# A change to a kernel

A Trainium2 kernel in Tile. Each change is traced through the code before it is run; then its result is given, and at the end why.

## The inputs

From the reference program:

~~~python
D_MODEL = 1024
BATCH = 1
SEQ = 512
DEPTH = 1
CTX_LEN = 256
GRID_W = 64
N_MIXERS = 3
CHUNK = 64
Q_BLOCK = 128
EPS = 1e-6
GDN_HEADS = 8
GDN_DK = D_MODEL // GDN_HEADS
GDN_DV = D_MODEL // GDN_HEADS
GDN_CONV = 5
GDN_IN = 2 * GDN_HEADS * GDN_DK + 2 * GDN_HEADS * GDN_DV + 4 * GDN_HEADS
MLSTM_HEADS = 8
MLSTM_DQK = D_MODEL // (2 * MLSTM_HEADS)
MLSTM_DV = D_MODEL // MLSTM_HEADS
MLSTM_IN = 2 * MLSTM_HEADS * MLSTM_DQK + 2 * MLSTM_HEADS * MLSTM_DV + 4 * MLSTM_HEADS
ATTN_HEADS = 8
ATTN_KV_HEADS = 2
ATTN_GROUP = ATTN_HEADS // ATTN_KV_HEADS
ATTN_DH = D_MODEL // ATTN_HEADS
ATTN_IN = (ATTN_HEADS + 2 * ATTN_KV_HEADS) * ATTN_DH
ROPE_THETA = 10000.0
FFN_DIM = ((8 * D_MODEL // 3 + 127) // 128) * 128
FFN_CONV = 3
F32 = jnp.float32
DEPTH_2 = 2
MEM_LEN = 256
MASK_VALUE = -1e30
TINY = 1e-30
A_HEADS = 8
A_NOPE = 64
A_ROPE = 32
A_V = 64
A_Q_RANK = 384
A_KV_RANK = 256
A_QBLOCK = 128
B_HEADS = 8
B_DK = 128
B_DV = 64
B_CHUNK = 16
C_HEADS = 8
C_KV_HEADS = 2
def setup_inputs(seed=0):
    out = dict(first_inputs(seed))
    for name, value in second_inputs(seed + 1).items():
        if name != "x":
            out[name + "_2"] = value
    return out
def setup_inputs(seed=0):
    import zlib
    import numpy as np
    out = dict(_drawn_inputs(seed))
    spreads = {}
    factors = {'c_ctx': 3.87,
     'norm1_g': 5.922,
     'norm2_g': 5.338,
     'ffn_conv_b': 8.0,
     'gdn_norm_g': 8.0,
     'a_gq_2': 8.0,
     'a_gkv_2': 8.0,
     'b_gout_2': 6.671,
     'c_sink_2': 8.0,
     'g_x_2': 8.0,
     'g_mem_2': 8.0,
     'g_ffn_2': 2.676,
     'g_final_2': 2.821}
    for name, (base, spread) in spreads.items():
        noise = np.random.default_rng([zlib.crc32(name.encode()), seed]).standard_normal(out[name].shape)
        drawn = base * np.exp(spread * noise) if base else spread * noise
        out[name] = jnp.asarray(drawn.astype(out[name].dtype))
    for name, factor in factors.items():
        out[name] = (out[name] * factor).astype(out[name].dtype)
    return out
~~~

## The kernel

This version passes the check below. Parts that the changes do not touch are left out, as marked.

~~~python
import math
from contextlib import ExitStack, contextmanager
import numpy as np
import concourse.bass as bass
import concourse.tile as tile
from concourse import mybir
F32 = mybir.dt.float32
F32R = mybir.dt.float32r
BF16 = mybir.dt.bfloat16
I32 = mybir.dt.int32
AF = mybir.ActivationFunctionType
ALU = mybir.AluOpType
AX = mybir.AxisListType
PSUM = bass.MemoryType.PSUM
DRAM = bass.MemoryType.DRAM
P = 128
# ... lines 17 to 21 left out
class Prog:
    WR, WH = 3, 2
    def __init__(self, tc, ctx, ins):
# ... lines 25 to 28 left out
        self.stage = "S"
        self.cnt = {}
        self.cst = ctx.enter_context(tc.tile_pool(name="cst", bufs=1))
        self.wp = ctx.enter_context(tc.tile_pool(name="wp", bufs=2))
        self.dr = ctx.enter_context(tc.tile_pool(name="dr", bufs=1, space=DRAM))
        self.sm = self.sp = None
        self.kc = {}
    def nm(self, s):
        self.n += 1
        return f"{self.stage}_{s}_{self.n}"
    @contextmanager
    def pool(self, name, keep=False):
        with self.tc.tile_pool(name=name, bufs=1) as pool:
            old = self.sm, self.sp
            if keep:
                self.sp = pool
            else:
                self.sm = pool
            yield pool
            self.sm, self.sp = old
    def t(self, tag, bufs, cols=512, dtype=F32, keep=False, pool=None):
        pool = pool or (self.sp if keep else self.sm)
# ... lines 51 to 61 stand in the diff
        t = self.t(tag, bufs, cols, keep=keep, pool=pool)
        self.nc.sync.dma_start(t, src)
        return t
    def pick(self, key, seq):
        i = self.cnt.get(key, 0)
# ... lines 67 to 80 left out
    def split(self, src, tag, bufs, scale=None, n=512, le="v", keep=False, pool=None):
        nc = self.nc
        hi = self.t(tag, bufs, n, F32R, keep, pool)
        lo = self.t(tag, bufs, n, F32R, keep, pool)
        if scale is None:
            self.cast_hi("a", hi, src)
            self.sub_lo(le, lo, src, hi)
        else:
            nc.scalar.activation(hi, src, AF.Identity, scale=scale)
            nc.vector.scalar_tensor_tensor(lo, src, scale, f32(hi), ALU.mult, ALU.subtract)
        return hi, lo
    def wraw(self, src):
        raw = self.wp.tile([P, 1024], F32, tag="wraw", name=self.nm("wr"), bufs=self.WR)[:, :src.shape[-1]]
        self.nc.sync.dma_start(raw, src)
        return raw
    def wload_cols(self, name, b, f0, F):
        raw = self.wraw(self.ins[name][b][:, f0:f0 + F])
        hi = self.wp.tile([P, 1024], F32R, tag="whi", name=self.nm("wh"), bufs=self.WH)[:, :F]
        lo = self.wp.tile([P, 1024], F32R, tag="wlo", name=self.nm("wl"), bufs=self.WH)[:, :F]
# ... lines 100 to 110 left out
        nc.tensor.matmul(ps, wh, xh, start=start, stop=False)
        nc.tensor.matmul(ps, wh, xl, start=False, stop=False)
        nc.tensor.matmul(ps, wl, xh, start=False, stop=stop)
    def gemm_block(self, ps, w, X, C, c0, kt, n=512, k0=0, first=True, last=True):
        wh, wl = w
        for k in range(kt):
            sl = slice(k * C + c0, k * C + c0 + P)
            xh, xl = X[k0 + k]
            self.mm3(ps, (wh[:, sl], wl[:, sl]), (xh[:, :n], xl[:, :n]),
                     first and k == 0, last and k == kt - 1)
    def strip(self, name, b, X, n=512):
        ps = self.ps()[:, :n]
        self.gemm_block(ps, self.wload(name, b, 1024), X, P, 0, 8, n=n)
        return ps
# ... lines 125 to 143 left out
    def load_consts(self):
        nc = self.nc
        nc.scalar.preload_act_table_set("natural_log_exp_and_others")
        self.vec = self.cst.tile([P, self.ins["vec"].shape[1]], F32, tag="vec", name="vec")
        nc.sync.dma_start(self.vec, self.ins["vec"])
        self.cstt = self.cst.tile([P, self.ins["cst"].shape[1]], F32, tag="cstt", name="cstt")
# ... lines 150 to 161 left out
    def rsqrt(self, src, n, y, m, t):
        nc = self.nc
        nc.scalar.activation(y, src, AF.Ln, scale=1.0 / n, bias=self.eps[:y.shape[0]])
# ... lines 165 to 170 left out
    def rsqrt_small(self, src, n, width):
        y, m, t = (self.sp.tile([P, 16], F32, tag="rq" + c, name=self.nm("rq"), bufs=4)[:, :width] for c in "ymt")
        return self.rsqrt(src, n, y, m, t), m
    def square_add(self, acc, x, last=False):
        nc = self.nc
        n = x.shape[-1]
        sq = self.t("sq", 3, keep=True)[:, :n]
        nc.scalar.activation(sq, x, AF.Square)
        if acc is None:
            return sq
        (nc.vector if last else nc.gpsimd).tensor_tensor(sq, acc, sq, ALU.add)
        return sq
    def rstd_rows(self, acc, n, width=512):
        ps = self.ps("a")[:, :width]
        self.nc.tensor.matmul(ps, self.ones, acc, start=True, stop=True)
        y, m, t = (self.t("r" + c, b, keep=True)[:, :width] for c, b in (("y", 2), ("m", 1), ("t", 1)))
        return self.rsqrt(ps, n, y, m, t)
    def rstd_cols(self, acc, n, ntile):
        ps = self.ps("a")[:, :ntile]
# ... lines 190 to 192 left out
    def sigmoid(self, z, a):
        nc = self.nc
        nc.vector.scalar_tensor_tensor(a, z, -1.0, z, ALU.mult, ALU.min)
        nc.scalar.activation(a, a, AF.Exp)
        nc.scalar.activation(a, a, AF.Ln, bias=self.one)
        nc.vector.scalar_tensor_tensor(a, z, 0.0, a, ALU.min, ALU.subtract)
        nc.scalar.activation(a, a, AF.Exp)
        return a
def blocks(w, cols, C, kt=None):
    K = w.shape[0]
    kt = K // 128
    w = w[:, cols].reshape(kt, 128, len(cols) // C, C)
    return np.ascontiguousarray(w.transpose(2, 1, 0, 3).reshape(len(cols) // C, 128, kt * C))
# ... lines 206 to 208 left out
def rows(v):
    v = np.asarray(v).reshape(1, -1)
    return np.broadcast_to(v, (128, v.shape[1]))
# ... lines 212 to 219 left out
def rope_tables():
    half = 16
    inv = (np.float32(10000.0) ** (-np.arange(half, dtype=np.float32) / np.float32(half))).astype(np.float32)
    ang = np.arange(512, dtype=np.float32)[:, None] * inv[None, :]
# ... lines 224 to 228 left out
class Pack:
    def __init__(self):
        self.parts, self.off, self.n = [], {}, 0
    def add(self, name, a):
        a = np.asarray(a)
        if a.shape[0] < 128:
            a = np.concatenate([a, np.zeros((128 - a.shape[0], a.shape[1]), a.dtype)], 0)
        self.off[name] = (self.n, a.shape[1])
        self.parts.append(a)
        self.n += a.shape[1]
# ... lines 239 to 244 left out
def second_constants():
# ... lines 246 to 257 left out
    st = np.ones(512, np.float32)
    st[::16] = 0
    k.add("chunkf", rows(st))
# ... lines 261 to 395 left out
class Box:
    pass
# ... lines 398 to 400 left out
def mem_norm(p, raw, new, tmp):
    nc = p.nc
    p.mem_rk = p.cst.tile([P, 256], F32, tag="mem_rk", name="mem_rk")
    p.mem_rc = p.cst.tile([P, 2], F32, tag="mem_rc", name="mem_rc")
    S = []
    for k in range(0, 8, 2):
        sq = new()
        nc.scalar.activation(sq, pairs(p, raw(), k), AF.Square)
        S += [sq[:, :256], sq[:, 256:]]
    ps = p.ps()
    for k, s in enumerate(S):
        nc.tensor.matmul(ps[:, :256], p.ones, s, start=k == 0, stop=k == 7)
    for t in range(2):
        for k, s in enumerate(S):
            nc.tensor.matmul(ps[:, 256 + t:257 + t], s[:, t * P:t * P + P], p.ones[:, 0:1], start=k == 0, stop=k == 7)
    r = p.rsqrt(ps[:, :258], D, new()[:, :258], tmp(258), tmp(258))
    nc.vector.tensor_copy(p.mem_rk, r[:, :256])
    nc.vector.tensor_copy(p.mem_rc, r[:, 256:])
    p.kd = [[p.dram([P, 512], "kd") for h in range(4)] for l in range(2)]
    p.vd = [[[p.dram([P, 512], "vd") for n in range(2)] for t in range(2)] for l in range(2)]
def mem_split(p, l, raw, new):
    X = []
    for k in range(0, 8, 2):
        r, hi, lo = pairs(p, raw(), k), new(), new()
        for i in range(2):
            c = slice(i * 256, i * 256 + 256)
            g = p.col(f"g_mem{l}")[:, k + i:k + i + 1]
            p.nc.scalar.activation(hi[:, c], r[:, c], AF.Identity, scale=g)
            p.nc.vector.scalar_tensor_tensor(lo[:, c], r[:, c], g, f32(hi[:, c]), MULT, SUB)
            X.append((hi[:, c], lo[:, c]))
    return X
def mem_keys(p, l, X, m, out):
    ps = p.strip(f"x_wk{l}", m, X, n=256)
    p.nc.vector.tensor_tensor(out, ps, p.mem_rk, MULT)
    p.nc.sync.dma_start(p.kd[l][m // 2][:, (m % 2) * 256:(m % 2) * 256 + 256], out)
def mem_values(p, l, X, n, out):
    pst = [p.ps() for _ in range(2)]
    p.rows_gemm(f"x_wv{l}", n * 4, X, pst)
    for t in range(2):
        f = out()
        p.nc.scalar.activation(f, pst[t], AF.Identity, scale=p.mem_rc[:, t:t + 1])
        p.nc.sync.dma_start(p.vd[l][t][n], f)
# ... lines 443 to 448 left out
        ps = p.ps("a")
# ... lines 450 to 461 left out
def lower_bounds(p):
    nc = p.nc
    d, pz, na, sp = (p.cst.tile([P, 16], F32, tag=f"lb_{n}", name=f"lb_{n}") for n in ("d", "pz", "na", "sp"))
# ... lines 465 to 468 left out
    nc.scalar.activation(sp, na, AF.Ln, bias=p.one)
# ... lines 470 to 488 left out
    def __init__(self, p, gain, keep=False):
        self.p, self.gain, self.keep = p, gain, keep
        self.acc = None
        self.X, self.x, self.xd = [], [], []
# ... lines 493 to 511 left out
        p.X = self.X
# ... lines 513 to 515 left out
    ps = p.strip(name, b, p.X)
# ... lines 517 to 527 left out
def mla(p, l, G):
# ... lines 529 to 558 left out
    ps = p.strip(w_in, at["kr"], p.X)
# ... lines 560 to 574 left out
        ps = p.ps()
# ... lines 576 to 584 left out
    for pr in range(4):
        if pr % 2 == 0:
            wq = p.wload(f"w_uq{l}", 2 + pr // 2, 768)
# ... lines 588 to 590 left out
        QK = []
        for hh in range(2):
            h = pr * 2 + hh
            half = slice(hh * 64, hh * 64 + 64)
# ... lines 595 to 604 left out
        for hh in range(2):
            half = slice(hh * 64, hh * 64 + 64)
            qh, ql, kh, kl = QK[hh]
            for q2 in range(2):
                pth = p.t("s4", 4, 1024, F32R).rearrange("p (k q) -> p k q", k=4)
                ptl = p.t("s4", 4, 1024, F32R).rearrange("p (k q) -> p k q", k=4)
                for qi in range(2):
# ... lines 612 to 614 left out
                    sc = p.ps("a")
# ... lines 616 to 635 left out
def window(p, l, G):
# ... lines 637 to 639 left out
    K = p.split(strip_r(p, w_in, at["ck"]), "K", 2)
# ... lines 641 to 646 left out
    for s in range(4):
        qh, ql = p.split(strip_r(p, w_in, at["cq2"] + s), "Q", 8, le="g")
        O = p.ps("o")
        Y = p.t("y", 2)
        for kv in range(2):
            h = s + 4 * kv
            R = slice(kv * 64, kv * 64 + 64)
# ... lines 654 to 656 left out
            E = []
            for qb in range(4):
                k0, k1 = max(qb - 1, 0), min(qb + 2, 4)
                W = (k1 - k0) * P
                qs = slice(qb * P, qb * P + P)
                ks = slice(k0 * P, k1 * P)
                sc = p.ps("a")[:, :W]
# ... lines 664 to 674 left out
            for qb in range(4):
                k0, k1 = max(qb - 1, 0), min(qb + 2, 4)
                W = (k1 - k0) * P
# ... lines 678 to 698 left out
def hgrn(p, l, G):
# ... lines 700 to 710 left out
    O = None
    for h in range(8):
        if h % 2 == 0:
            O = p.ps("o")
# ... lines 715 to 719 left out
        if h % 2 == 1:
            o, sq = p.t("ho", 2), p.t("hsq", 2)
# ... lines 722 to 729 left out
def hgrn_head(p, l, G, h, Vb, O):
# ... lines 731 to 779 left out
    def level(lev, d):
# ... lines 781 to 784 left out
        for i, src in enumerate((qd[d], kend[d])):
            sv = src.rearrange("p (n two m t) -> p n two m t", two=2, m=m, t=16)[:, :, sides[i]]
            xv = XE[:, lev, d].rearrange("p (n two m) -> p n two m", two=2, m=m)[:, :, sides[i]]
            dv = t[:, i * 256:i * 256 + 256].rearrange("p (n m t) -> p n m t", m=m, t=16)
# ... lines 789 to 795 left out
    for d, DD in ((0, Df), (1, Db)):
        lvs = [level(0, d), level(1, d)]
        for t in range(4):
# ... lines 799 to 808 left out
            for lev, h2 in ((0, 32), (1, 64)):
                for g in range(64 // h2):
                    o = g * 2 * h2
                    k0 = (t * P + o) // 2
                    qq, kk = lvs[lev][0][:, k0:k0 + h2], lvs[lev][1][:, k0:k0 + h2]
# ... lines 814 to 821 left out
    bc = lambda a: a.unsqueeze(1).broadcast_to([P, 4, P])
# ... lines 823 to 861 left out
def out_proj(p, name, Y, gain, kt=8, keep=False, cols=False):
    R = Resid(p, gain, keep)
    for m in range(8):
        ps = p.ps()
# ... lines 866 to 872 left out
def cross(p, l):
# ... lines 874 to 876 left out
    for h in range(4):
        kh, kl = p.split(p.load(p.kd[l][h], "kvl", 2), "K", 4, le="g")
        Q = [p.split(strip_r(p, f"x_wq{l}", h * 2 + j), "Q", 6) for j in range(2)]
        pth = p.t("s4", 4, 1024, F32R).rearrange("p (k q) -> p k q", k=2)
        ptl = p.t("s4", 4, 1024, F32R).rearrange("p (k q) -> p k q", k=2)
        for qb in range(4):
            qs = slice(qb * P, qb * P + P)
            sc = p.ps("a")[:, :256]
            for j in range(2):
                c = slice(j * 256, j * 256 + 256)
                p.mm3(sc, (Q[j][0][:, qs], Q[j][1][:, qs]), (kh[:, c], kl[:, c]), j == 0, j == 1)
            negm = p.small([P, 1], "st", 12)
            den = p.small([P, 1], "st", 12)
            nc.vector.tensor_reduce(negm, sc, AX.X, MAX, negate=True)
            nc.vector.tensor_scalar(negm, negm, 1 / 16, None, MULT)
            e = softmax_rows(p, sc, 1 / 16, negm, den, 256)
# ... lines 893 to 899 left out
            nc.vector.tensor_tensor(ptl[:, :, qs], ptv, f32(pth[:, :, qs]), SUB)
        for j in range(2):
# ... lines 902 to 906 left out
            Y.append(p.split(o, "Y", 16))
    return Y
def ffn(p, l):
    nc = p.nc
    U = []
    for m in range(22):
        z1 = strip_r(p, f"f_w13{l}", m * 2, "z", 3)
        z3 = strip_r(p, f"f_w13{l}", m * 2 + 1, "z", 3)
        a = p.sigmoid(z1, p.t("za", 3, keep=True))
        nc.gpsimd.tensor_tensor(z1, z1, z3, MULT)
        nc.vector.tensor_tensor(z1, z1, a, MULT)
        U.append(p.split(z1, "U", 44, le="g"))
    return U
def layer(p, l):
    G = Box()
    G.at = w2cols()[1]
    G.y = {"a": [], "b": [], "c": []}
    G.acc = [None] * 8
    with p.pool(f"hg{l}"):
        p.stage = f"hg{l}"
        hgrn(p, l, G)
    with p.pool(f"mla{l}"):
        p.stage = f"mla{l}"
        mla(p, l, G)
    with p.pool(f"br{l}") as br:
        with p.pool(f"win{l}"):
            p.stage = f"win{l}"
            window(p, l, G)
        with p.pool(f"M{l}"):
            p.stage = f"br{l}"
            for n in "bac":
                M = branch(p, l, G, br, n)
            p.stage = f"wo{l}"
            out_proj(p, f"w_out{l}", M, p.col(f"g_x{l}"))
    with p.pool(f"cr{l}"):
        p.stage = f"cr{l}"
        Y = cross(p, l)
        p.stage = f"xo{l}"
        out_proj(p, f"x_wo{l}", Y, p.col(f"g_ffn{l}"))
    with p.pool(f"ffn{l}"):
        p.stage = f"ffn{l}"
        U = ffn(p, l)
        p.stage = f"f2{l}"
        if l == 0:
            out_proj(p, f"f_w2{l}", U, p.col("g_mix1"), kt=22, cols=True)
        else:
            R = out_proj(p, f"f_w2{l}", U, None, kt=22, keep=True)
            final(p, R)
def final(p, R):
    nc = p.nc
    p.stage = "fin"
    for k in range(8):
        t = R.x[k]
        nc.vector.scalar_tensor_tensor(t, t, p.col("g_final")[:, k:k + 1], p.r, MULT, MULT)
        nc.sync.dma_start(p.out[k * P:(k + 1) * P, :], t)
MULT, ADD, SUB, MAX, MIN = ALU.mult, ALU.add, ALU.subtract, ALU.max, ALU.min
NT = 6
L0 = 258
class Modulation:
    def __init__(self, p, row):
# ... lines 967 to 970 left out
        self.sc = sc = p.small([P, 8, 2], "silc", 1)
        a = p.small([P, 16], "sila", 1)
        for i, (n, row) in enumerate((("c", row), ("c_ctx", rowc))):
            nc.vector.tensor_tensor(sc[:, :, i], p.col(n), p.sigmoid(p.col(n), a[:, 8 * i:8 * i + 8]), MULT)
            for q in range(2):
                ps = p.ps("ab"[i])
                for j in range(4):
                    dg = p.t("dg", 4, P)
                    nc.vector.tensor_scalar(dg, p.ident, sc[:, q * 4 + j, i:i + 1], None, MULT)
                    nc.tensor.matmul(ps[:, j * P:j * P + P], p.ones, dg, start=True, stop=True)
                nc.scalar.copy(row[:, q * 512:q * 512 + 512], ps)
        p.modl = p.cst.tile([P, 48], F32, tag="modl", name="modl")
        p.modc = p.cst.tile([P, 16], F32, tag="modc", name="modc")
    def column(self, j, n, pool=None):
        p = self.p
        for o in range(0, 1024, n):
            t = p.load(p.ins["w_mod"][j][:, o:o + n], "wm", 4 if j < 16 else 2, n, pool=pool)
            for i, dst in enumerate((p.modl, p.modc) if j < 16 else (p.modl,)):
                out = t if i == 1 or j >= 16 else p.t("wmj", 1, n)
                p.nc.vector.tensor_tensor_reduce(out, t, self.rows[i][:, o:o + n], 1.0,
                                                 (dst if o else p.col("b_mod"))[:, j:j + 1], MULT, ADD,
                                                 accum_out=dst[:, j:j + 1])
    def by_tensor(self):
        p, nc = self.p, self.p.nc
        ps = p.ps("o")
        for j in range(7):
            w = p.wraw(p.ins["w_mods"][j])
            for k in range(8):
                nc.tensor.matmul(ps[:, 2 * j:2 * j + 2], w[:, k * P:k * P + P], self.sc[:, k], start=k == 0, stop=k == 7)
        v = ps[:, :14].rearrange("p (j w) -> p j w", w=2)
        for i, dst in enumerate((p.modl, p.modc)):
            nc.vector.tensor_tensor(dst[:, 9:16], v[:, :, i], p.col("b_mod")[:, 9:16], ADD)
def modulated(p, x, r, gain, mod, base, new, pack=1):
    nc = p.nc
    n = r.shape[-1]
    a = p.small([P, 8], "gs8", 2)
    nc.vector.scalar_tensor_tensor(a, mod[:, base + 8:base + 16], 1.0, gain, ADD, MULT)
    X = []
    hs = None
    for k in range(8):
        h = p.t("mh", 4)[:, :n]
        nc.gpsimd.tensor_tensor(h, x[k], r, MULT)
        nc.vector.tensor_scalar(h, h, a[:, k:k + 1], mod[:, base + k:base + k + 1], MULT, ADD)
        if k % pack == 0:
            hs = (new(), new())
# ... lines 1016 to 1019 left out
        X.append((hi, lo))
    return X
def norm_rows(p, x):
# ... lines 1023 to 1025 left out
    return p.rstd_rows(acc, D, x[0].shape[-1])
def tcol(t):
    return t * P if t < 2 else L0 + (t - 2) * P
def gates(p, H, C, gd):
    nc = p.nc
    w = p.wload("gdn_in", 24, 1024)
    pl, pc = p.ps(), p.ps()
    p.gemm_block(pl, w, H, P, 0, 8)
    p.gemm_block(pc[:, :256], w, C, P, 0, 8, n=256)
    bl, bcx = p.t("qT", 2), p.t("qT", 2)
    nc.scalar.copy(bl[:32], pl[:32])
    nc.scalar.copy(bcx[:32, :256], pc[:32, :256])
    pt = p.ps("b")
    for t in range(NT):
        src = bcx[:32, t * P:t * P + P] if t < 2 else bl[:32, (t - 2) * P:(t - 2) * P + P]
        nc.tensor.transpose(pt[:, t * 32:t * 32 + 32], src, p.ident[:32, :32])
    v = pt[:, :NT * 32].rearrange("p (t d k h) -> p t d k h", d=2, k=2, h=8)
    sh = [P, NT, 2, 8]
    new = lambda n, s=sh: gd.pool.tile(s, F32, tag="gt" + n, name="gt" + n, bufs=1)
    beta, x, pz, na = (new(n) for n in ("b", "x", "z", "a"))
# ... lines 1046 to 1048 left out
    nc.vector.tensor_tensor(na, pz, na, SUB)
    nc.scalar.activation(na, na, AF.Exp)
    nc.scalar.activation(na, na, AF.Ln, bias=p.one)
    nc.vector.tensor_tensor(pz, pz, na, SUB)
    nc.scalar.activation(beta, pz, AF.Exp)
    nc.vector.tensor_tensor(x, v[:, :, :, 1, :], four("dt"), ADD)
    nc.vector.tensor_scalar(pz, x, 0.0, None, MAX)
    nc.vector.scalar_tensor_tensor(na, pz, -2.0, x, MULT, ADD)
    nc.scalar.activation(na, na, AF.Exp)
    nc.scalar.activation(na, na, AF.Ln, bias=p.one)
    nc.vector.tensor_tensor(pz, pz, na, ADD)
    ea = new("ea", [P, 16])
    nc.scalar.activation(ea, p.col("a_log"), AF.Exp)
    nc.vector.tensor_scalar(ea, ea, -1.0, None, MULT)
    g = new("g")
    nc.vector.tensor_tensor(g, pz, ea.rearrange("p (d h) -> p d h", d=2).unsqueeze(1).broadcast_to(sh), MULT)
    gd.beta, gd.g = beta, g
    ps = p.ps("a")
# ... lines 1067 to 1072 left out
    ex = new("ex", [P, 4, NT, 2, 8])
    nc.scalar.activation(ex.rearrange("p a t d h -> p (a t d h)"), ps[:, :384], AF.Exp)
    gd.e, gd.dl = ex[:, 0], ex[:, 1]
    gd.al = [ex[:, 2], ex[:, 3]]
    gd.rki = new("rki", [P, NT, 8])
    gd.rq = new("rq", [P, 4, 8])
    gd.rb, gd.kd = new("rb"), new("kd")
def conv_silu(p, strip, pl, pc, tag, bufs):
    nc = p.nc
    wc = lambda k: p.col("convw")[:, k * 24 + strip:k * 24 + strip + 1]
    if pc is not None:
        full = p.t(tag, bufs, L0 + 512)
        segs = [(pl, full[:, L0:L0 + 512], 512), (pc[:, :256], full[:, 0:256], 256)]
        nc.gpsimd.memset(full[:, 256:L0], 0.0)
    else:
        full = p.t(tag, bufs)
        segs = [(pl, full, 512)]
    for src, dst, n in segs:
        nc.scalar.activation(dst, src, AF.Identity, scale=wc(2))
        for k in (0, 1, 3, 4):
# ... lines 1093 to 1099 stand in the diff
    nc.vector.scalar_tensor_tensor(a, full, 0.0, a, MIN, SUB)
    nc.scalar.activation(a, a, AF.Exp)
    nc.gpsimd.tensor_tensor(full, full, a, MULT)
    return full
def head_prep(p, h, H, C, gd, grp):
    nc = p.nc
    hh = h % 2
    def proj(i, ctx):
        w = p.wload("gdn_in", h * 3 + i, 1024)
        pl = p.ps()
        p.gemm_block(pl, w, H, P, 0, 8)
        if not ctx:
            return pl, None
        pc = p.ps()
# ... lines 1114 to 1127 stand in the diff
    nc.vector.tensor_tensor(gd.rki[:, :, h], r, m, MULT)
    nc.vector.tensor_tensor(r, r, r, MULT)
    for d in range(2):
        nc.vector.tensor_tensor(gd.rb[:, :, d, h], r, gd.beta[:, :, d, h], MULT)
        nc.vector.tensor_tensor(gd.kd[:, :, d, h], gd.rb[:, :, d, h], gd.dl[:, :, d, h], MULT)
    for t in range(NT):
# ... lines 1134 to 1156 stand in the diff
            qs = slice(q * 32, q * 32 + 32)
            cs = (q % 2) * 32
            nc.sync.dma_start(grp.dN[d][hh, :, q].rearrange("t j i -> j t i"), six(N)[qs, :, cs:cs + 32])
            if q % 2 == b:
                nc.scalar.copy(grp.NB[qs, hh], six(N)[qs, :, a * 32:a * 32 + 32])
    qk = p.ps("a")
    r, m = lengths(qT, 512, qk[:, 256:], [t * P for t in range(4)])
    nc.vector.tensor_scalar(gd.rq[:, :, h], r, 128.0 ** -0.5, None, MULT)
    for t in range(4):
        for c in range(2):
# ... lines 1167 to 1173 stand in the diff
    def tiles(ps, o, src, t0, n):
        for t in range(n):
            nc.tensor.transpose(ps[:, o + t * P:o + t * P + P], src[:, tcol(t0 + t):tcol(t0 + t) + P], p.ident)
    def scaled(dst, src, t0, n):
        for t in range(n):
            c = slice(t * P, t * P + P)
# ... lines 1180 to 1194 stand in the diff
    scaled(kv[:, 256:], ps[:, 256:], 4, 2)
    keep(grp.dk, kv[:, :256], 4, 2)
    keep(grp.dv, kv[:, 256:], 4, 2)
def new_group(p, gi, pool):
    g = Box()
    g.i = gi
    g.pool = pool
    g.dk, g.dv = p.dram([NT, P, 2, P], "dk"), p.dram([NT, P, 2, P], "dv")
    g.dq, g.dQK = p.dram([P, 2, 512], "dq"), p.dram([P, 2, 4, 2, 64], "dQK")
    g.dN = [p.dram([2, NT, 4, 32, 32], "dN") for d in range(2)]
    g.dR = [[p.dram([2, NT, 4, 32, 32], "dR") for k in range(2)] for d in range(2)]
    g.NB = pool.tile([P, 2, NT, 32], F32, tag="NB", name=f"NB{gi}", bufs=2)
    return g
def inverses(p, grp):
    nc = p.nc
    pool = grp.pool
    n = 112
    rows = (slice(0, 48), slice(64, 112))
    sq = lambda a: a.rearrange("p (j i) -> p j i", j=32)
    X, nb = (p.t(f"i{c}", 1, 1024, pool=pool) for c in "xn")
    nc.gpsimd.memset(nb[32:64], 0.0)
    for d in range(2):
        nc.sync.dma_start(X[rows[d]], grp.dN[d].rearrange("h t q j i -> (h t q) (j i)"))
    nc.scalar.mul(nb[rows[0]], X[rows[0]], -1.0)
    nc.scalar.mul(sq(nb)[rows[1]], sq(X)[rows[1]].rearrange("p j i -> p i j"), -1.0)
    nc.gpsimd.memset(X[:n], 0.0)
    nc.gpsimd.memset(X[:n, ::33], 1.0)
    nv, xv = sq(nb)[:n], sq(X)[:n]
    for k in range(31, 0, -1):
        t = p.t("it", 1, 384, pool=pool)[:n, :k * (32 - k)].rearrange("p (j c) -> p j c", j=k)
# ... lines 1225 to 1231 stand in the diff
    nc.scalar.copy(sq(tr)[rows[1]], sq(X)[rows[1]].rearrange("p j i -> p i j"))
    for d in range(2):
        R_, T_ = (X, tr) if d == 0 else (tr, X)
        nc.sync.dma_start(grp.dR[d][0].rearrange("h t q j i -> (h t q) (j i)"), R_[rows[d]])
        nc.sync.dma_start(grp.dR[d][1].rearrange("h t q j i -> (h t q) (j i)"), T_[rows[d]])
        first = 0 if d == 0 else 1
        for h in range(2):
            nc.gpsimd.memset(grp.R[d][h], 0.0)
            for q in range(4):
                qs = slice(q * 32, q * 32 + 32)
                nc.sync.dma_start(grp.R[d][h][qs, :, qs], grp.dR[d][0][h, :, q].rearrange("t j i -> j t i"))
                if q % 2 == first:
                    nc.sync.dma_start(TB[qs, h], grp.dR[d][1][h, :, q].rearrange("t j i -> j t i"))
    px, pr = p.ps("a"), p.ps("b")
    x = p.t("it", 1, 384, pool=pool)
    each = [(d, h, t, c, c * 64 + (d == 1) * 32, c * 64 + (d == 0) * 32, (h * NT + t) * 32)
            for d in range(2) for h in range(2) for t in range(NT) for c in range(2)]
    for d, h, t, c, rb, ra, o in each:
        nc.tensor.matmul(px[ra:ra + 32, o:o + 32], grp.NB[rb:rb + 32, h, t], TB[rb:rb + 32, h, t], start=True, stop=True)
    nc.scalar.copy(x, px[:, :384])
    for d, h, t, c, rb, ra, o in each:
        nc.tensor.matmul(pr[rb:rb + 32, o:o + 32], x[ra:ra + 32, o:o + 32], grp.R[d][h][ra:ra + 32, t, ra:ra + 32],
                         start=True, stop=True)
    for d in range(2):
        for c in range(2):
            rb, ra = c * 64 + (d == 1) * 32, c * 64 + (d == 0) * 32
# ... lines 1258 to 1267 stand in the diff
    hc = lambda h: slice(h * P, h * P + P)
    half = lambda c: slice(c * 64, c * 64 + 64)
    O, done = {}, {}
    S = [None, None]
    def prepare(step, d):
        s = Box()
# ... lines 1274 to 1290 stand in the diff
            nc.scalar.copy(s.wq[:, :, c, half(c)], pw[:, :, c])
        if t >= 2:
            for c in range(2):
                o = (t - 2) * P + c * 64
                nc.sync.dma_start(s.wq[:, :, c, half(1 - c)], grp.dq[:, :, o:o + 64])
            s.qk = p.load(grp.dQK[:, d, t - 2].rearrange("p h i -> p (h i)"), "sQK", 4, 128, pool=pool)
# ... lines 1297 to 1343 stand in the diff
            nc.vector.tensor_tensor(s.tmp, s.tmp, ps[:, :256], ADD)
            nc.gpsimd.tensor_tensor(o, o, s.tmp, ADD)
            finish(s.t - 2, o)
    def finish(t, o):
        bc = lambda a: a.unsqueeze(2).broadcast_to([P, 2, P])
        nc.gpsimd.tensor_tensor(v3(o), v3(o), bc(gd.rq[:, t, h0:h0 + 2]), MULT)
        ss = p.small([P, 2], "oss", 2, pool=pool)
        sq = new("osq", 1)
        for h in range(2):
            nc.scalar.activation(sq[:, hc(h)], o[:, hc(h)], AF.Square, accum_out=ss[:, h:h + 1])
        r, _ = p.rsqrt_small(ss, P, 2)
        nc.gpsimd.tensor_tensor(v3(o), v3(o), bc(r), MULT)
        d = p.dram([P, 256], "od")
        nc.sync.dma_start(d, o)
        gd.od[t, grp.i] = d
    nxt = [prepare(0, d) for d in range(2)]
    for step in range(NT):
        cur = nxt
        if step + 1 < NT:
            nxt = [prepare(step + 1, d) for d in range(2)]
        for i in range(2):
            for f in (first, second):
                for s in cur:
# ... lines 1367 to 1372 stand in the diff
    c1 = gd.pool.tile([P, n], F32, tag="c1", name="c1")
    nc.sync.dma_start(c1, p.ins["cst1"])
    gd.c = lambda name: c1[:, p.cst1_off[name][0]:sum(p.cst1_off[name])]
    gd.identb = gd.pool.tile([P, P], BF16, tag="identb", name="identb")
    nc.vector.tensor_copy(gd.identb, p.ident)
    gd.hsel, gd.negm = [], []
    for c in range(2):
        t = gd.pool.tile([P, P], F32, tag=f"hsel{c}", name=f"hsel{c}")
        nc.vector.memset(t, 0.0)
        nc.vector.memset(t[c * 64:c * 64 + 64], 1.0)
        gd.hsel.append(t)
    for m in ("negf", "negb"):
# ... lines 1385 to 1390 stand in the diff
    gd.od, gd.gate = {}, []
# ... lines 1392 to 1398 stand in the diff
            xc = []
            for k in range(4):
                t = p.t("xc", 4)
                nc.sync.dma_start(t.rearrange("p (k n) -> p k n", k=2),
                                  p.ins["ctxT"][2 * k:2 * k + 2].rearrange("k p n -> p k n"))
                xc += [t[:, :256], t[:, 256:]]
            mod.by_tensor()
            for j in range(9):
                mod.column(j, 1024)
            p.stage = "h"
            rl = norm_rows(p, xl)
            rc = norm_rows(p, xc)
# ... lines 1411 to 1463 stand in the diff
    p.stage = "gout"
    with p.pool("go"):
        Y = []
        for gi in range(4):
            o = [p.load(gd.od[t, gi], "ol", 8, 256) for t in range(4)]
            for h in range(2):
                g = p.load(gd.gate[gi * 2 + h], "gl", 3)
# ... lines 1471 to 1474 left out
                Y.append(p.split(g, "Y", 16, le="g"))
        x, acc = [], None
        p.xd = []
        for m in range(8):
            t = p.load(p.ins["xT"][m], "xg", 8)
            ps = p.strip("gdn_out", m, Y)
            nc.vector.scalar_tensor_tensor(t, ps, p.modl[:, 16 + m:17 + m], t, MULT, ADD)
            x.append(t)
            acc = p.square_add(acc, t, m == 7)
            d = p.dram([P, 512], "xd")
            nc.sync.dma_start(d, t)
            p.xd.append(d)
        r = p.rstd_rows(acc, D)
        H = modulated(p, x, r, p.col("norm2_g"), p.modl, 24, lambda: p.t("X", 16, dtype=F32R, keep=True))
    return H
def conv_glu(p, X):
    nc = p.nc
    with p.pool("glu"):
        p.stage = "glu"
        U = []
        for m in range(22):
            pv = p.strip("ffn_in", m * 2, X)
            pg = p.strip("ffn_in", m * 2 + 1, X)
# ... lines 1498 to 1500 left out
            nc.vector.scalar_tensor_tensor(t[:, 1:], pg[:, :511], wc(0), t[:, 1:], MULT, ADD)
            nc.vector.scalar_tensor_tensor(t[:, :511], pg[:, 1:], wc(2), t[:, :511], MULT, ADD)
            a = p.sigmoid(t, p.t("za", 3, keep=True))
            nc.vector.tensor_tensor(t, pv, t, MULT)
            nc.gpsimd.tensor_tensor(t, t, a, MULT)
            U.append(p.split(t, "U", 44, le="g"))
        p.stage = "gl2"
        acc, x = None, []
        for m in range(8):
# ... lines 1510 to 1513 left out
            xo = p.load(p.xd[m], "xo", 2, keep=True)
            t = p.t("X", 16, keep=True)
            nc.vector.scalar_tensor_tensor(t, ps, p.modl[:, 40 + m:41 + m], xo, MULT, ADD)
            acc = p.square_add(acc, t, m == 7)
            x.append(t)
        r = p.rstd_rows(acc, D)
        p.stage = "fin1"
        R = Resid(p, p.col("g_mix0"))
        for k in range(8):
            t = p.t("x", 3, keep=True)
            nc.vector.scalar_tensor_tensor(t, x[k], p.col("fnorm")[:, k:k + 1], r, MULT, MULT)
            R.take(t)
        R.done(True)
def body(tc, names, aps, out, offs):
    with ExitStack() as ctx:
        p = Prog(tc, ctx, dict(zip(names, aps)))
        p.out = out
# ... lines 1531 to 1537 stand in the diff
            p.stage = "set"
            with p.pool("set"):
                lower_bounds(p)
                window_bias(p)
            conv_glu(p, H)
            for l in range(2):
                layer(p, l)
def arrays_of(inputs):
    ins = {k: np.asarray(v) for k, v in inputs.items()}
# ... lines 1547 to 1557 left out
def kernel(**inputs):
# ... lines 1559 to 1564 left out
    aps = [nc.dram_tensor(f"in_{n}_dram", a.shape, dt(a), kind="ExternalInput").ap() for n, a in arrays.items()]
# ... lines 1566 to 1568 left out
    r = _run(nc, [{f"in_{n}_dram": a for n, a in arrays.items()}], core_ids=[0])
    return np.ascontiguousarray(np.asarray(r.results[0]["out_0_dram"]).T).reshape(1, S, D)
~~~

## The check

Each version is built for the chip and then run in the instruction-level simulator with its race detector on. The run must end, and the outputs must be finite and agree with the reference within bounds. A version can fail by a data race, a semaphore race, a deadlock, NaN or inf, wrong values, a read of memory that it has not written, or a refusal by the build. The simulator fills memory that was never written with NaN and refuses most reads of bytes that still belong to an earlier tile. Tile gives a tile its slot at its first write; tiles of one tag take their slots in the order in which the code first writes them, while other ready work may be reordered; a deadlock over slots is found when the kernel is built. The race detector takes semaphore waits and drains, with what follows from them, as order. Queue order serves between TensorE's matmuls and transposes, except in the row-tile case below; on another engine it does not order a compute instruction's write after an earlier compute instruction's read, whatever the distance. It also counts as data races, when nothing orders them, two engines on one PSUM bank and 32-partition quadrant, reads included; two matmuls from different row tiles of one tiling mode into one bank and quadrant; and two Pool instructions in which different Q7 cores both read or both write the same 16 partitions, the cores being counted from each operand's start partition. A wait on an engine's compute instruction covers its earlier compute instructions. Most reads of SBUF or PSUM bytes last written under another tensor's name are refused, padding included.

## Change 1, to the kernel above

~~~diff
--- before.py
+++ after.py
@@ -51,11 +51,15 @@
         return pool.tile([P, cols], dtype, tag=tag, name=self.nm(tag), bufs=bufs)
     def small(self, shape, tag, bufs, dtype=F32, pool=None):
         return (pool or self.sm).tile(shape, dtype, tag=tag, name=self.nm(tag), bufs=bufs)
+    @contextmanager
     def banks(self, **bufs):
-        self.psb = bufs
-        return self.tc.tile_pool(name="pp", bufs=1, space=PSUM)
+        with ExitStack() as st:
+            self.psb = {t: (st.enter_context(self.tc.tile_pool(name="ps" + t, bufs=1, space=PSUM)), n)
+                        for t, n in bufs.items()}
+            yield
     def ps(self, tag="g"):
-        return self.pp.tile([P, 512], F32, tag=tag, name=self.nm("ps" + tag), bufs=self.psb[tag])
+        pool, n = self.psb[tag]
+        return pool.tile([P, 512], F32, tag=tag, name=self.nm("ps" + tag), bufs=n)
     def dram(self, shape, tag):
         return self.dr.tile(shape, F32, name=self.nm(tag))
     def load(self, src, tag, bufs, cols=512, keep=False, pool=None):
@@ -1093,7 +1097,7 @@
             s = k - 2
             a, b = max(0, -s), n - max(0, s)
             nc.vector.scalar_tensor_tensor(dst[:, a:b], src[:, a + s:b + s], wc(k), dst[:, a:b], MULT, ADD)
-    a = p.t("cs", 2, L0 + 512)[:, :full.shape[-1]]
+    a = p.t("cs", 3, L0 + 512)[:, :full.shape[-1]]
     nc.scalar.activation(a, full, AF.Abs)
     nc.scalar.activation(a, a, AF.Exp, scale=-1.0)
     nc.scalar.activation(a, a, AF.Ln, bias=p.one)
@@ -1114,14 +1118,14 @@
         p.gemm_block(pc[:, :256], w, C, P, 0, 8, n=256)
         return pl, pc
     def lengths(src, n, ps, cols):
-        sq = p.t("cs", 2, L0 + 512)[:, :n]
+        sq = p.t("cs", 3, L0 + 512)[:, :n]
         nc.scalar.activation(sq, src[:, :n], AF.Square)
         for i, c in enumerate(cols):
             nc.tensor.matmul(ps[:, i:i + 1], sq[:, c:c + P], p.ones[:, 0:1], start=True, stop=True)
         return p.rsqrt_small(ps[:, :len(cols)], 1.0, len(cols))
-    kT = conv_silu(p, 8 + h, *proj(0, True), "kT", 2)
+    kT = conv_silu(p, 8 + h, *proj(0, True), "kT", 3)
     qT = conv_silu(p, h, *proj(1, False), "qT", 2)
-    vT = conv_silu(p, 16 + h, *proj(2, True), "vT", 1)
+    vT = conv_silu(p, 16 + h, *proj(2, True), "vT", 2)
     nc.sync.dma_start(grp.dq[:, hh], qT)
     ps = p.ps("a")
     r, m = lengths(kT, L0 + 512, ps[:, 384:], [tcol(t) for t in range(NT)])
@@ -1134,23 +1138,23 @@
         for c in range(2):
             s = kT[:, tcol(t) + c * 64:tcol(t) + c * 64 + 64]
             nc.tensor.matmul(ps[c * 64:c * 64 + 64, t * 64:t * 64 + 64], s, s, start=True, stop=True)
-    kk = p.t("kk", 1, 384)
+    kk = p.t("kk", 2, 384)
     nc.scalar.copy(kk, ps[:, :384])
     E = []
     six = lambda a: a.rearrange("p (t i) -> p t i", t=NT)
     for d in range(2):
-        G = p.t("G", 1, 384)
+        G = p.t("G", 2, 384)
         nc.gpsimd.tensor_tensor(six(G), gd.g[:, :, d, h:h + 1].broadcast_to([P, NT, 64]),
                                 gd.c("gge" if d else "gle").unsqueeze(1).broadcast_to([P, NT, 64]), MULT)
         ps = p.ps("a")[:, :384]
         nc.tensor.matmul(ps, gd.c("lt" if d else "gt"), G, start=True, stop=False)
         nc.tensor.matmul(six(ps), gd.identb, gd.negm[d].unsqueeze(1).broadcast_to([P, NT, 64]), start=False, stop=True)
-        e = p.t("E", 2, 384)
+        e = p.t("E", 3, 384)
         nc.scalar.activation(e, ps, AF.Exp)
         ev = six(e)
         nc.gpsimd.tensor_tensor(ev, ev, gd.rb[:, :, d, h:h + 1].broadcast_to([P, NT, 64]), MULT)
         E.append(e)
-        N = p.t("N", 2, 384)
+        N = p.t("N", 3, 384)
         nc.vector.tensor_tensor(N, kk, e, MULT)
         b, a = (0, 1) if d == 0 else (1, 0)
         for q in range(4):
@@ -1167,7 +1171,7 @@
             o = t * P + c * 64
             nc.tensor.matmul(qk[c * 64:c * 64 + 64, t * 64:t * 64 + 64], kT[:, L0 + o:L0 + o + 64], qT[:, o:o + 64],
                              start=True, stop=True)
-    QK = p.t("QK", 1)
+    QK = p.t("QK", 2)
     for d in range(2):
         nc.vector.tensor_tensor(QK[:, d * 256:d * 256 + 256], qk[:, :256], E[d][:, 128:384], MULT)
     nc.sync.dma_start(grp.dQK[:, :, :, hh].rearrange("p d t i -> p (d t) i"), QK.rearrange("p (t i) -> p t i", i=64))
@@ -1180,15 +1184,15 @@
             nc.scalar.activation(dst[:, c], src[:, c], AF.Identity, scale=gd.rki[:, t0 + t, h:h + 1])
     def keep(dst, src, t0, n):
         nc.sync.dma_start(dst[t0:t0 + n, :, hh, :].rearrange("t p c -> p t c"), src.rearrange("p (t c) -> p t c", t=n))
-    ps, kt = p.ps("b"), p.t("kv", 2)
+    ps, kt = p.ps("b"), p.t("kv", 3)
     tiles(ps, 0, kT, 0, 4)
     nc.scalar.copy(kt, ps)
     keep(grp.dk, kt, 0, 4)
-    ps, vt = p.ps("b"), p.t("kv", 2)
+    ps, vt = p.ps("b"), p.t("kv", 3)
     tiles(ps, 0, vT, 0, 4)
     scaled(vt, ps, 0, 4)
     keep(grp.dv, vt, 0, 4)
-    ps, kv = p.ps("b"), p.t("kv", 2)
+    ps, kv = p.ps("b"), p.t("kv", 3)
     tiles(ps, 0, kT, 4, 2)
     tiles(ps, 256, vT, 4, 2)
     nc.scalar.copy(kv[:, :256], ps[:, :256])
@@ -1225,7 +1229,7 @@
         nc.gpsimd.tensor_tensor(t, nv[:, :k, k:k + 1].broadcast_to([n, k, 32 - k]),
                                 xv[:, k:k + 1, k:].broadcast_to([n, k, 32 - k]), MULT)
         nc.gpsimd.tensor_tensor(xv[:, :k, k:], xv[:, :k, k:], t, ADD)
-    grp.R = [[pool.tile([P, NT, P], F32, tag="R", name=p.nm("R"), bufs=8) for h in range(2)] for d in range(2)]
+    grp.R = [[pool.tile([P, NT, P], F32, tag="R", name=p.nm("R"), bufs=12) for h in range(2)] for d in range(2)]
     TB = pool.tile([P, 2, NT, 32], F32, tag="TB", name=p.nm("TB"), bufs=1)
     tr = nb
     nc.scalar.copy(sq(tr)[rows[0]], sq(X)[rows[0]].rearrange("p j i -> p i j"))
@@ -1258,10 +1262,9 @@
             for h in range(2):
                 nc.scalar.mul(grp.R[d][h][rb:rb + 32, :, ra:ra + 32],
                               pr[rb:rb + 32, h * 192:h * 192 + 192].rearrange("p (t i) -> p t i", t=NT), -1.0)
-def scan(p, grp, gd):
+def scan(p, grp, gd, pool, fill):
     nc = p.nc
     mm = nc.tensor.matmul
-    pool = grp.pool
     new = lambda tag, bufs, cols=256: p.t(tag, bufs, cols, pool=pool)
     h0 = grp.i * 2
     v3 = lambda a: a.rearrange("p (h c) -> p h c", h=2)
@@ -1274,17 +1277,17 @@
         s.d, s.step = d, step
         s.t = t = step if d == 0 else (1 - step if step < 2 else 7 - step)
         s.bc = lambda a: a[:, t, d, h0:h0 + 2].unsqueeze(2).broadcast_to([P, 2, P])
-        k4 = p.load(grp.dk[t].rearrange("p h c -> p (h c)"), "k4", 2, 256, pool=pool)
-        v4 = p.load(grp.dv[t].rearrange("p h c -> p (h c)"), "v4", 2, 256, pool=pool)
-        ke, s.kd = new("ke", 2), new("kd", 3)
+        k4 = p.load(grp.dk[t].rearrange("p h c -> p (h c)"), "k4", 3, 256, pool=pool)
+        v4 = p.load(grp.dv[t].rearrange("p h c -> p (h c)"), "v4", 3, 256, pool=pool)
+        ke, s.kd = new("ke", 2), new("kd", 4)
         nc.gpsimd.tensor_tensor(v3(ke), v3(k4), s.bc(gd.e), MULT)
         nc.gpsimd.tensor_tensor(v3(s.kd), v3(k4), s.bc(gd.kd), MULT)
-        ps = p.ps("o")
+        ps = p.ps()
         for h in range(2):
             R = grp.R[d][h][:, t]
             mm(ps[:, hc(h)], R, v4[:, hc(h)], start=True, stop=True)
             mm(ps[:, 256 + h * P:384 + h * P], ke[:, hc(h)], R, start=True, stop=True)
-        s.u, s.wq = new("u", 3), new("wq", 3, 512).rearrange("p (h c i) -> p h c i", h=2, c=2)
+        s.u, s.wq = new("u", 4), new("wq", 4, 512).rearrange("p (h c i) -> p h c i", h=2, c=2)
         nc.scalar.copy(s.u, ps[:, :256])
         pw = ps[:, 256:].rearrange("p (h c i) -> p h c i", h=2, c=2)
         for c in range(2):
@@ -1297,47 +1300,50 @@
         return s
     def first(s, c):
         S0 = S[s.d]
-        s.y = new("y", 3) if c == (0 if s.d == 0 else 1) else s.y
+        s.y = new("y", 4) if c == (0 if s.d == 0 else 1) else s.y
         if S0 is None:
             nc.vector.tensor_copy(s.y[half(c)], s.u[half(c)])
             return
-        ps = p.ps("c")
+        s.pc = p.ps("cd"[s.d])
+        ps = s.pc[:, :256]
         for h in range(2):
             if s.t < 2:
                 mm(ps[half(c), hc(h)], s.wq[:, h, c, half(c)], S0[:, hc(h)], start=True, stop=True)
             else:
                 mm(ps[:, hc(h)], s.wq[:, h, c], S0[:, hc(h)], start=True, stop=True)
-        nc.vector.tensor_tensor(s.y[half(c)], s.u[half(c)], ps[half(c), :256], SUB)
+        nc.vector.tensor_tensor(s.y[half(c)], s.u[half(c)], ps[half(c)], SUB)
         if s.t >= 2:
             if c == (0 if s.d == 0 else 1):
-                s.tmp = new("tmp", 3)
-            nc.vector.tensor_tensor(v3(s.tmp)[half(c)], v3(ps[half(1 - c), :256]), s.bc(gd.e)[half(c)], MULT)
+                s.tmp = new("tmp", 4)
+            nc.vector.tensor_tensor(v3(s.tmp)[half(c)], v3(ps[half(1 - c)]), s.bc(gd.e)[half(c)], MULT)
     def second(s, c):
         S0 = S[s.d]
         if s.step == NT - 1 and c == (1 if s.d == 0 else 0):
             return
-        ps = p.ps("c")
+        if S0 is None:
+            s.pc = p.ps("cd"[s.d])
+        ps = s.pc[:, 256:]
         for h in range(2):
             mm(ps[:, hc(h)], s.kd[half(c), hc(h)], s.y[half(c), hc(h)], start=True, stop=True)
         S1 = new(f"S{s.d}", 2)
         if S0 is None:
-            nc.scalar.copy(S1, ps[:, :256])
+            nc.scalar.copy(S1, ps)
         else:
             Sa = new("Sa", 2)
             for h in range(2):
                 nc.scalar.activation(Sa[:, hc(h)], S0[:, hc(h)], AF.Identity,
                                      scale=gd.al[c][:, s.t, s.d, h0 + h:h0 + h + 1])
-            nc.vector.tensor_tensor(S1, Sa, ps[:, :256], ADD)
+            nc.vector.tensor_tensor(S1, Sa, ps, ADD)
         S[s.d] = S1
     def output(s):
         if s.t < 2:
             return
-        ps = p.ps("o")
+        ps = p.ps("g" if grp.i == 3 and s.step == NT - 1 else "o")
         for h in range(2):
             for c in range(2):
                 mm(ps[half(c), hc(h)], s.qk[half(c), h * 64:h * 64 + 64], s.y[half(c), hc(h)], start=True, stop=True)
         if s.t not in O:
-            O[s.t] = new("O", 4)
+            O[s.t] = new("O", 5)
             nc.vector.tensor_tensor(O[s.t], s.tmp, ps[:, :256], ADD)
         else:
             o = O[s.t]
@@ -1367,6 +1373,7 @@
                     f(s, i if s.d == 0 else 1 - i)
         for s in cur:
             output(s)
+        fill(step)
 def gdn_consts(p, gd):
     nc = p.nc
     n = p.ins["cst1"].shape[1]
@@ -1385,6 +1392,40 @@
         t = gd.pool.tile([P, 64], BF16, tag=m, name=m)
         nc.vector.tensor_copy(t, gd.c(m))
         gd.negm.append(t)
+def others(p, gd, H, mod, new, z, pool):
+    nc = p.nc
+    todo = []
+    Z = Box()
+    def gate(m):
+        t = z("z")
+        nc.scalar.copy(t, p.strip("gdn_gate", m, H))
+        a = p.sigmoid(t, z("z2"))
+        nc.gpsimd.tensor_tensor(t, t, a, MULT)
+        d = p.dram([P, 512], "gate")
+        nc.sync.dma_start(d, t)
+        gd.gate.append(d)
+        mod.column(16 + m, 512, pool)
+    def norm():
+        mem_norm(p, new("C", 8, F32), new("H", 16, F32), lambda n: z("z2")[:, :n])
+    def split(l):
+        Z.X = mem_split(p, l, new("C", 8, F32), new("H", 16))
+    def keys(l, m):
+        mem_keys(p, l, Z.X, m, z("z")[:, :256])
+        mod.column(24 + l * 12 + m, 512, pool)
+    def values(l, n):
+        mem_values(p, l, Z.X, n, lambda: z("z"))
+        for j in range(2):
+            mod.column(32 + l * 12 + n * 2 + j, 512, pool)
+    for m in range(8):
+        todo.append((5.1, lambda m=m: gate(m)))
+    todo.append((5, norm))
+    for l in range(2):
+        todo.append((0, lambda l=l: split(l)))
+        for m in range(8):
+            todo.append((2.6, lambda l=l, m=m: keys(l, m)))
+        for n in range(2):
+            todo.append((10.2, lambda l=l, n=n: values(l, n)))
+    return todo
 def gdn(p):
     nc = p.nc
     gd = Box()
@@ -1392,7 +1433,7 @@
     with p.pool("GA", keep=True) as ga, p.tc.tile_pool(name="HC", bufs=1) as hc:
         gd.pool = ga
         new = lambda tag, n, dtype=F32R: lambda: hc.tile([P, 512], dtype, tag=tag, name=p.nm(tag), bufs=n)
-        with p.pool("stk", keep=True), p.pool("st"), p.banks(g=3, a=2, b=2, o=1) as p.pp:
+        with p.pool("stk", keep=True), p.pool("st"), p.banks(g=3, a=2, b=2, o=1):
             p.stage = "mod"
             mod = Modulation(p, ga.tile([P, 1024], F32, tag="rowl", name="rowl"))
             xl = [p.load(p.ins["xT"][k], "xl", 8) for k in range(8)]
@@ -1411,53 +1452,37 @@
             H = modulated(p, xl, rl, p.col("norm1_g"), p.modl, 0, new("H", 16))
             C = modulated(p, xc, rc, p.col("norm1_g"), p.modc, 0, new("C", 8), pack=2)
             gdn_consts(p, gd)
-        with p.tc.tile_pool(name="sc", bufs=1) as sc, p.pool("prep"), p.banks(g=3, a=1, b=1, o=1, c=2) as p.pp:
-            grps = [new_group(p, gi, sc) for gi in range(4)]
-            p.stage = "gat"
-            gates(p, H, C, gd)
-            def prep(g):
-                for h in (2 * g, 2 * g + 1):
-                    p.stage = f"prep{h}"
-                    head_prep(p, h, H, C, gd, grps[g])
+        with p.tc.tile_pool(name="iv", bufs=1) as iv:
+            grps = [new_group(p, gi, iv) for gi in range(4)]
             def inv(g):
                 p.stage = f"inv{g}"
                 inverses(p, grps[g])
-            def scn(g):
-                p.stage = f"scan{g}"
-                scan(p, grps[g], gd)
-            prep(0)
-            prep(1)
-            inv(0)
-            scn(0)
-            prep(2)
-            inv(1)
-            scn(1)
-            prep(3)
-            inv(2)
-            scn(2)
-            p.stage = "ogate"
-            for m in range(8):
-                z = p.t("qT", 2)
-                nc.scalar.copy(z, p.strip("gdn_gate", m, H))
-                a = p.sigmoid(z, p.t("cs", 2, L0 + 512)[:, :512])
-                nc.gpsimd.tensor_tensor(z, z, a, MULT)
-                d = p.dram([P, 512], "gate")
-                nc.sync.dma_start(d, z)
-                gd.gate.append(d)
-                mod.column(16 + m, 512, sc)
-            inv(3)
-            scn(3)
-            p.stage = "mem"
-            mem_norm(p, new("C", 8, F32), new("H", 16, F32), lambda n: p.t("cs", 2, L0 + 512)[:, :n])
-            for l in range(2):
-                X = mem_split(p, l, new("C", 8, F32), new("H", 16))
-                for m in range(8):
-                    mem_keys(p, l, X, m, p.t("qT", 2)[:, :256])
-                    mod.column(24 + l * 12 + m, 512, sc)
-                for n in range(2):
-                    mem_values(p, l, X, n, lambda: p.t("qT", 2))
-                    for j in range(2):
-                        mod.column(32 + l * 12 + n * 2 + j, 512, sc)
+            with p.pool("prep"), p.banks(g=3, a=3, b=2):
+                p.stage = "gat"
+                gates(p, H, C, gd)
+                for h in range(8):
+                    p.stage = f"prep{h}"
+                    head_prep(p, h, H, C, gd, grps[h // 2])
+                    if h in (3, 5):
+                        inv(h // 2 - 1)
+            with p.pool("scan") as sp, p.banks(g=3, o=1, c=1, d=1, a=1, b=1):
+                todo = others(p, gd, H, mod, new, lambda n: p.t(n, 2, pool=iv), sp)
+                spent = 0
+                def fill(upto):
+                    nonlocal spent
+                    while todo and spent < upto:
+                        cost, f = todo.pop(0)
+                        stage, p.stage = p.stage, "fill"
+                        f()
+                        p.stage = stage
+                        spent += cost
+                fill(20)
+                for g in range(4):
+                    p.stage = f"scan{g}"
+                    scan(p, grps[g], gd, sp, lambda step: fill(20 + (g * NT + step + 1) * 5.6))
+                    if g < 2:
+                        inv(g + 2)
+                fill(1000)
     return gd
 def gdn_out(p, gd):
     nc = p.nc
@@ -1531,7 +1556,7 @@
         p.vec_off, p.cst_off, p.cst1_off, p.cst2_off = offs
         p.load_consts()
         gd = gdn(p)
-        with p.pool("P2", keep=True), p.banks(g=3, a=2, b=2, o=1) as p.pp:
+        with p.pool("P2", keep=True), p.banks(o=1, a=2, b=2, g=3):
             p.stage = "set"
             layer_consts(p)
             H = gdn_out(p, gd)
~~~

### Trace

1. The hunks in order:
   - `banks` becomes a context manager opening one PSUM pool per tag; `ps` looks up `self.psb[tag]`.
   - More buffers: `cs` 3, `kT` 3, `vT` 2, `kk` 2, `G` 2, `E` 3, `N` 3, `QK` 2, `kv` 3, `R` 12.
   - `scan` takes `pool` and `fill`; `k4`, `v4`, `kd`, `u`, `wq`, `y`, `tmp`, `O` grow.
   - `prepare` moves from PSUM tag `o` to `g`. `first` and `second` share `s.pc` (tag `c` or `d`). The `output` calls of group 3's last step take `g`.
   - `others` queues gate, memory and modulation work; `gdn` is split into a prep phase and a scan phase.
   - The last `banks` call is reordered.

2. PSUM count. The first phase has 3+2+2+1=8 banks, prep `g=3, a=3, b=2`=8, scan `g=3, o=1, c=1, d=1, a=1, b=1`=8, and P2 8. Tags requested in prep: `gates` uses g, b, a; `head_prep` g, a, b; `inverses` a, b. In scan: `prepare` and `strip` g, `first`/`second` c, d, `output` o or g, `inverses` a, b, `mem_norm`/`mem_values` g. Every printed key exists. The pools are entered and left as a stack.

3. SBUF space. HC, wp, cst and GA are unchanged, so the rest is compared with the passing version.
   - Old `sc`: NB 3072, R 24576, TB 1536, `ix`/`in` 8192, `it` 1536, scan tiles with `wm` about 41 KiB; near 80900 bytes. Old prep is 34856, together about 115700.
   - New `iv`: 3072+36864+1536+8192+1536, plus `z` and `z2` 8192, is 59392. New prep: kT 9240, cs 9240, vT 6160, qT 4096, kk 3072, G 3072, E 4608, N 4608, QK 4096, kv 6144, total 54336; together 113728.
   - The scan phase is `iv` plus about 50 KiB, which is smaller again.

   The peak falls by about 2 KB, so no refusal follows.

4. NB slots, two buffers. `new_group` names four tiles, but slots come at first write. NB0 is written in heads 0-1, NB1 in heads 2-3. `if h in (3, 5): inv(h // 2 - 1)` gives inv(0) after head 3 and inv(1) after head 5. NB2 is first written in head 4, after inv(0) has read NB0; NB3 in head 6, after inv(1). inv(2) and inv(3) follow in the scan phase. No cycle.

5. R slots, 12. inv(0), inv(1) and inv(2) take 4+4+4. inv(3) comes after scan(1) and needs group 0's four, whose last reader is in scan(0), earlier in the code. inv(2) follows scan(0) and precedes scan(2); inv(3) precedes scan(3). Each R exists before its scan.

6. Does `s.pc` with one buffer per direction lock? At step 0, i=0, `S0 is None`: `first` only copies `u` to `y`; `second` allocates `pc` and writes columns 256:512, and `S1` copies those. At i=1, `first` takes a new `pc`, waiting on that copy, which is earlier code. In a middle step the order is first d0 (c), first d1 (d), second d0, second d1; each `second` fills the tile of its own `first`. At step 5, i=1, `second` returns before touching `pc`, whose readers are only those in `first`. Each release depends on earlier code.

7. Are the bytes read from `pc` written? For `s.t < 2` only `half(c)` is written, and only `ps[half(c)]` is read. For `s.t >= 2` the stationary operand is `s.wq[:, h, c]`, 128 columns, so both halves of columns 0:256 are written; its other half comes from `grp.dq`. `second` has 128 output partitions, so 256:512 is full. `start=True` in `second` clears the bank's bits, but no matmul here accumulates onto an earlier one, and the data in 0:256 remains. The Trainium skill's PSUM page says that only bits are cleared.

8. Does PE collide with the vector read of `pc`? The `tmp` read of `ps[half(1 - c)]` follows the subtraction, while `second` needs only `y`, so data flow alone would let the matmul into 256:512 run beside it. That is one bank and the same quadrants. Both are accesses of one tile, however, and Tile serializes any same-bank pair of two engines within a tensor, so a wait is emitted.

9. Row tiles in that bank. `first` has K=128; `second` has K=64 at row 0 or 64. `second` waits on `y`, hence on the vector read of `first`'s result. Two `second` calls with different `c` use different `pc` tiles, with readers between them. `output` writes `ps[half(c)]` from row `half(c)`, so the two row tiles meet different quadrants, in `g` as in `o`.

10. Scan rotation. Two tiles of `u`, `wq`, `kd`, `sQK`, `y` are made per step, and current plus next is four: it fits. `O`: steps 2 and 3 create t=2,5 then 3,4; four live of five. `S0`/`S1` tags have two, and the one reused was last read by earlier calls. `g`, three buffers: `prepare` empties its tile through scalar copies into `u` and `wq`, whose slots wait only on the step before last, so fill strips between do not close a ring.

11. Fill order. `todo` is eight gates, norm, then split/8 keys/2 values per layer. `fill(20)` runs four gates (20.4). Total cost is 40.8+5+2·41.2=128.2, under the final 154, and `fill(1000)` drains any rest. Could norm overwrite H or C early? C's last readers are `head_prep`, already coded. H's last readers are the gates, all ahead of norm in the list. Norm takes five H tiles, each split eight: 21 over 16 slots, the later ones reusing released norm slots. The lambdas bind `m`, `l`, `n` as defaults, and the one using `g` runs in its own iteration.

12. New temporaries. `gate` writes `z` by scalar copy and `z2` inside `sigmoid` before either is read. Norm needs two `z2` of [P,512] cut to 258, with two buffers. `mod.column(16 + m, 512, pool)` and later columns have `out = t`, so no `wmj`; `self.rows[0]` is the `rowl` tile in GA, still open. `p.kd`/`p.vd` and `mem_rk` are made in norm before keys. Columns 16..23 come with gates, 24..31 with keys 0, 32..35 with values 0, 36..43 with keys 1, 44..47 with values 1: all 48 are written.

13. Pool engine and DRAM. The gate's product is an aligned full-partition operation; the `inverses` operations are unchanged. `dk`, `dv`, `dq`, `dQK` are stored in prep under the group's DRAM tiles before the loads in scan, tracked by Tile. Left-out lines (`rows_gemm`, `pairs`, 1067-1072) are untouched.

14. Forecast: no printed line leaves a race, ring or unwritten read. The riskiest new access is PE writing `s.pc[:, 256:]` beside the vector read of `s.pc[:, :256]`; the shared tile `s.pc = p.ps("cd"[s.d])` closes it through same-bank tracking. A pass is expected.

Verdict before the run: it passes the check (chance of passing: 87 in 100).

### Result

The version passed the check.

## Why change 1 passed

A near version deadlocked:

~~~text
DeadlockException: Deadlock detected!
Tile inv2_R_660_3845 (needed by I-3854, InstMemset from kernel.py::1239) is waiting for a slot of tag 'R' of pool 'iv' (bufs=8); all of that tag's slots are held by inv0_R_394_2051, inv0_R_395_2052, inv0_R_396_2053, inv0_R_397_2054, inv1_R_527_2948, inv1_R_528_2949, inv1_R_529_2950, inv1_R_530_2951.
Tile mem_C_1773_7831 (needed by I-7832, InstDMACopy from kernel.py::399) is waiting for a slot of tag 'C' of pool 'HC' (bufs=8); all of that tag's slots are held by mem_C_1638_7228, mem_C_1640_7232, mem_C_1642_7236, mem_C_1644_7240, mem_C_1665_7295, mem_C_1668_7303, mem_C_1671_7311, mem_C_1674_7319.
[cut]
~~~

From that version to this one (the hunks that bear on the fault; 12 others are left out):

~~~diff
--- before.py
+++ after.py
@@ -1226,5 +1230,5 @@
                                 xv[:, k:k + 1, k:].broadcast_to([n, k, 32 - k]), MULT)
         nc.gpsimd.tensor_tensor(xv[:, :k, k:], xv[:, :k, k:], t, ADD)
-    grp.R = [[pool.tile([P, NT, P], F32, tag="R", name=p.nm("R"), bufs=8) for h in range(2)] for d in range(2)]
+    grp.R = [[pool.tile([P, NT, P], F32, tag="R", name=p.nm("R"), bufs=12) for h in range(2)] for d in range(2)]
     TB = pool.tile([P, 2, NT, 32], F32, tag="TB", name=p.nm("TB"), bufs=1)
     tr = nb
@@ -1425,36 +1464,24 @@
                     p.stage = f"prep{h}"
                     head_prep(p, h, H, C, gd, grps[h // 2])
-                    if h in (3, 5, 7):
+                    if h in (3, 5):
                         inv(h // 2 - 1)
-            with p.pool("scan") as sp, p.banks(g=2, a=1, b=1, o=2, c=1, d=1) as p.pp:
-                def scn(g):
+            with p.pool("scan") as sp, p.banks(g=3, o=1, c=1, d=1, a=1, b=1):
+                todo = others(p, gd, H, mod, new, lambda n: p.t(n, 2, pool=iv), sp)
+                spent = 0
+                def fill(upto):
+                    nonlocal spent
+                    while todo and spent < upto:
+                        cost, f = todo.pop(0)
+                        stage, p.stage = p.stage, "fill"
+                        f()
+                        p.stage = stage
+                        spent += cost
+                fill(20)
+                for g in range(4):
                     p.stage = f"scan{g}"
-                    scan(p, grps[g], gd, sp)
-                scn(0)
-                inv(3)
-                scn(1)
-                scn(2)
-                scn(3)
-                p.stage = "ogate"
-                for m in range(8):
-                    z = p.t("z", 2)
-                    nc.scalar.copy(z, p.strip("gdn_gate", m, H))
-                    a = p.sigmoid(z, p.t("z2", 2))
-                    nc.gpsimd.tensor_tensor(z, z, a, MULT)
-                    d = p.dram([P, 512], "gate")
-                    nc.sync.dma_start(d, z)
-                    gd.gate.append(d)
-                    mod.column(16 + m, 512, sp)
-                p.stage = "mem"
-                mem_norm(p, new("C", 8, F32), new("H", 16, F32), lambda n: p.t("z2", 2)[:, :n])
-                for l in range(2):
-                    X = mem_split(p, l, new("C", 8, F32), new("H", 16))
-                    for m in range(8):
-                        mem_keys(p, l, X, m, p.t("z", 2)[:, :256])
-                        mod.column(24 + l * 12 + m, 512, sp)
-                    for n in range(2):
-                        mem_values(p, l, X, n, lambda: p.t("z", 2))
-                        for j in range(2):
-                            mod.column(32 + l * 12 + n * 2 + j, 512, sp)
+                    scan(p, grps[g], gd, sp, lambda step: fill(20 + (g * NT + step + 1) * 5.6))
+                    if g < 2:
+                        inv(g + 2)
+                fill(1000)
     return gd
 def gdn_out(p, gd):
~~~

The weakest place is tag `R`: each `inverses` call writes four tiles that stay in use until that group's `scan` has read them. In the near version `bufs=8`, and `if h in (3, 5, 7)` ran `inv(2)` in the prep phase, before `scn(0)`.

The message shows this: `inv2_R_660_3845` waits at its memset, and the eight slots are held by four `inv0_R` and four `inv1_R` tiles, all still needed by scans not yet reached. The scan opens its own pools after `p.pool("prep")` and its `p.banks` close, so likely scan 0 could not get its space while `inv(2)` was unfinished. The message is cut, so that last link is not shown; the `mem_C` wait is likely a follow-on.

Here two changes keep it right: `bufs=12`, and `if h in (3, 5)` with `inv(g + 2)` after `scan(p, grps[g], gd, sp, ...)`. Groups 0, 1 and 2 fill 12 slots; `inv(3)` reuses group 0's, whose readers all stand earlier in the code. By this count either change alone would have opened the ring, but neither was tried alone: not run.

The check states that a tile takes its slot at its first write; that the slot is held until the last accessor is Tile's release rule, which the check does not spell out. The message, with all eight slots held, agrees with both.

On a chip. No chip run of this version is shown, and a pass in the simulator leaves that open.

The trace in hindsight. The forecast was right. Step 5 decided it: 4+4+4 tiles in 12 slots, and `inv(3)` after the scan that frees group 0's four. Step 4 did the same for `NB`. The pass settles the doubts over `s.pc` sharing one bank, the `g` rotation with fill work between scan steps, and the `H` and `C` reuse in `others`, as far as the simulator goes. Step 13 set aside left-out lines such as `rows_gemm` and `pairs` without seeing them. Step 5 argued from code order and did not weigh the closing of the prep pools.

To carry over. When work is moved across a pool boundary, count the live tiles of each tag held for later readers, and check that any tile needing a freed slot is first written after those readers in the code, not in a phase that must end before they can start.
